# Transformer forward pass: windowed attention, retrieved experts, dilated attention, gated feed-forward

A Trainium2 kernel in Tile, and a series of changes to it. Each change is traced through the code, then its result is given.

The kernel runs 512 tokens through windowed attention with a pooling branch and sigmoid gates, an expert layer, dilated attention with spatial gating, and a gated feed-forward network. Most matmuls split each operand into a high and a low F32R part and sum three products in PSUM through `mm3`. In the expert layer the first 128 tokens use indirect gathers accumulated into `hres[:, 0, :]`, and the other 384 go through 128 dense blocks, some of whose `u` activations are computed early and parked in DRAM. Tile pools give tiles of one tag a fixed number of slots, and Tile orders engines and DMAs by the reads and writes in code order. The expert loop stands under `tc.manual_schedule()` and loads, splits and consumes its blocks a few steps apart.

## The inputs

The reference program's inputs, by name, type and shape:

~~~text
x: float32 [1, 512, 1024]
ln_mix_g: float32 [1, 1024]
w_in: float32 [1, 1024, 3840]
b_in: float32 [1, 3840]
attn_sinks: float32 [1, 16]
w_attn_up: float32 [1, 1024, 1024]
w_pool_grp: float32 [1, 4, 128, 128]
pool_scale: float32 [1, 512]
w_pool_up: float32 [1, 512, 1024]
w_o: float32 [1, 1024, 1024]
ln_ffn_g: float32 [1, 1024]
w_query: float32 [1, 1024, 2048]
sub_keys: float32 [1, 8, 2, 128, 128]
u_experts: float32 [1, 16384, 1024]
v_experts: float32 [1, 16384, 1024]
ln_final_g: float32 [1024]
positions_2: int32 [1, 512]
pre_mix_norm_2: float32 [1, 1024]
w_in_2: float32 [1, 1024, 2560]
sgu_ln_gain_2: float32 [1, 512]
sgu_ln_bias_2: float32 [1, 512]
sgu_w_spatial_2: float32 [1, 8, 128, 128]
sgu_b_spatial_2: float32 [1, 8, 128]
attn_out_norm_2: float32 [1, 512]
sgu_out_norm_2: float32 [1, 512]
w_out_2: float32 [1, 1024, 1024]
post_mix_norm_2: float32 [1, 1024]
pre_ffn_norm_2: float32 [1, 1024]
w_gate_2: float32 [1, 1024, 2816]
w_up_2: float32 [1, 1024, 2816]
w_down_2: float32 [1, 2816, 1024]
post_ffn_norm_2: float32 [1, 1024]
~~~

## The kernel

This version passes the check below. Parts that the changes do not touch are left out, as marked.

~~~python
from contextlib import ExitStack
import numpy as np
import concourse.bass as bass
import concourse.tile as tile
from concourse import mybir
from concourse._compat import with_exitstack
F32 = mybir.dt.float32
F32R = mybir.dt.float32r
BF16 = mybir.dt.bfloat16
I32 = mybir.dt.int32
U32 = mybir.dt.uint32
AF = mybir.ActivationFunctionType
OP = mybir.AluOpType
AX = mybir.AxisListType
PSUM = bass.MemoryType.PSUM
S = 512
D = 1024
NT = S // 128
ND = D // 128
NEG = -1e30
NPARK = 68
NLEAD = 3
PARKS = ((), (2, 1), (2, 2), (2, 1))
GATH = (0, 1, 3, 3)
RATE = (0.9, 2.5)
DECODE = {(1, 1): 0, (1, 4): 2, (2, 3): 3}
ON_DVE = ((), (0, 2), (0, 1, 2), (0, 1, 2))
INV_FREQ = [1.0, 0.1939227432012558, 0.03760603070259094, 0.007292664609849453,
            0.0014142135623842478, 0.00027424818836152554, 5.3182957344688475e-05, 1.0313385246263351e-05]
TWO_PI = [6.28125, 0.0019378662109375, -2.562999725341797e-06, 3.968374517882012e-09]
PI_LO = 3.1415925
def row_bcast(ap, n):
    return bass.AP(tensor=ap.tensor, offset=ap.offset, ap=[[0, 128], [1, n]])
@with_exitstack
def body(ctx: ExitStack, tc: tile.TileContext, A: dict, out: bass.AP):
    nc = tc.nc
    V, SC, PE, GP, SY = nc.vector, nc.scalar, nc.tensor, nc.gpsimd, nc.sync
    const = ctx.enter_context(tc.tile_pool(name="const", bufs=1, reuse_waits="tile"))
    sm = ctx.enter_context(tc.tile_pool(name="sm", bufs=8, reuse_waits="tile"))
    ident = const.tile([128, 128], F32, name="ident")
    b_in = const.tile([128, 30], F32, name="b_in")
    pool_scale = const.tile([128, 4], F32, name="pool_scale")
    eps = const.tile([128, 2], F32, name="eps")
    V.memset(eps[:, 0:1], 1e-5)
    V.memset(eps[:, 1:2], 1e-6)
    def sqrt_ahead(after):
        w = sm.tile([128, 1], F32, name="warm", bufs=1)
        SC.activation(w, after, AF.Square)
        SC.activation(w, w, AF.Sqrt)
    sqrt_ahead(eps[:, 0:1])
    gn = ctx.enter_context(tc.tile_pool(name="gn", bufs=2, reuse_waits="tile"))
    def gain(name):
        g = gn.tile([128, D], F32, name="gain", tag="gain")
        SY.dma_start(g, row_bcast(A[name], D))
        return g
    def f(ap):
        return ap.bitcast(F32)
    def rstd_newton(var, which):
        w = sm.tile([128, 4], F32, name="nw")
# ... lines 60 to 68 left out
    def rstd_of(ss, n, which):
        sd = sm.tile([128, 1], F32, name="sd")
        SC.activation(sd, ss, AF.Sqrt, bias=eps[:, which:which + 1], scale=1.0 / n)
        r = sm.tile([128, 1], F32, name="rs")
        V.reciprocal(r, sd)
        return r
    def sumsq(junk_pool, x, n, scale=1.0):
        junk = junk_pool.tile([128, n], BF16, name="junk", tag="junk", bufs=1)
        ss = sm.tile([128, 1], F32, name="ss")
        SC.activation(junk, x, AF.Square, scale=scale, accum_out=ss)
        return ss
    def first_half(junk_pool, y):
        ss = sumsq(junk_pool, y, 512)
        b = sm.tile([128, 1], F32, name="half")
        V.tensor_scalar(b, ss, 1.0 / D, 1e-6, op0=OP.mult, op1=OP.add)
        return b
    def rstd_halves(junk_pool, b, y):
        ss = sumsq(junk_pool, y, 512)
        sd = sm.tile([128, 1], F32, name="sd")
        SC.activation(sd, ss, AF.Sqrt, bias=b, scale=1.0 / D)
        r = sm.tile([128, 1], F32, name="rs")
        V.reciprocal(r, sd)
        return r
    def split_psum(ps, hi, lo, scale=None):
        if scale is None:
            SC.activation(hi, ps, AF.Copy)
            V.tensor_tensor(lo, ps, f(hi), op=OP.subtract)
        else:
            SC.activation(hi, ps, AF.Copy, scale=scale)
            V.scalar_tensor_tensor(lo, ps, scale, f(hi), op0=OP.mult, op1=OP.subtract)
    wps = []
    def wload(src, shape):
        pool = wps[-1]
        raw = pool.tile(shape, F32, name="wraw", tag="wraw", bufs=3)
        SY.dma_start(raw, src)
        hi = pool.tile(shape, F32R, name="whi", tag="whi")
        SC.activation(hi, raw, AF.Copy)
        lo = pool.tile(shape, F32R, name="wlo", tag="wlo")
        V.tensor_tensor(lo, raw, f(hi), op=OP.subtract)
        return hi, lo
    def mm3(ps, ah, al, bh, bl, start, stop):
        PE.matmul(ps, lhsT=ah, rhs=bh, start=start, stop=False)
        PE.matmul(ps, lhsT=ah, rhs=bl, start=False, stop=False)
        PE.matmul(ps, lhsT=al, rhs=bh, start=False, stop=stop)
    def to_feature(pst, xs_of, hi, lo, tiles=range(NT), nd=ND):
        for t in tiles:
            xs = xs_of(t)
            sl = slice(t * 128, (t + 1) * 128)
            for c in range(nd // 4):
                ps = pst.tile([128, 4, 128], F32, name="tr", tag="tr")
                for k in range(4):
                    d = 4 * c + k
                    PE.transpose(ps[:, k, :], xs[:, d * 128:(d + 1) * 128], ident)
                split_psum(ps, hi[:, 4 * c:4 * c + 4, sl], lo[:, 4 * c:4 * c + 4, sl])
    def fm_block(ps, wh, wl, xh, xl, nk):
        for k in range(nk):
            mm3(ps, wh[:, k, :], wl[:, k, :], xh[:, k, :], xl[:, k, :], k == 0, k == nk - 1)
    def halves(mm_pool, srcs, xh, xl, fill, parts=(0, 1)):
        ws = [wload(src, [128, ND, 128]) for src in srcs]
        pss = [mm_pool.tile([128, S], F32, name="mm", tag="mm") for _ in srcs]
        for part in parts:
            sl = slice(part * 256, part * 256 + 256)
            if part == parts[1]:
                fill()
            for (wh, wl), ps in zip(ws, pss):
                fm_block(ps[:, sl], wh, wl, xh[:, :, sl], xl[:, :, sl], ND)
        return pss
    def whole(x):
        return lambda k, sl: x[:, k, sl]
    def token_major(pools, wname, cols, nk, xh, xl, sink, lead=1, group=2, order=range(NT)):
        for n, c in enumerate(cols):
            pss = {t: p.tile([128, 512], F32, name="mm", tag="mm") for t, p in zip(order, pools)}
            kp0 = 0
            while kp0 < nk // 2:
                size = lead if n == 0 and kp0 == 0 else 1
                if kp0 + group >= nk // 2:
                    size = group
                kps = range(kp0, min(kp0 + size, nk // 2))
                ws = {kp: wload(A[wname][c, kp], [128, 2, 512]) for kp in kps}
                for t in order:
                    sl = slice(t * 128, (t + 1) * 128)
                    for kp in kps:
                        wh, wl = ws[kp]
                        for kk in range(2):
                            k = 2 * kp + kk
                            mm3(pss[t], xh(k, sl), xl(k, sl), wh[:, kk, :], wl[:, kk, :],
                                k == 0, k == nk - 1)
                    if kps[-1] == nk // 2 - 1:
                        sink(c, t, pss[t])
                kp0 = kps[-1] + 1
    with ExitStack() as st:
        wps.append(st.enter_context(tc.tile_pool(name="wpa", bufs=3, reuse_waits="tile")))
        ft = st.enter_context(tc.tile_pool(name="ft", bufs=1, reuse_waits="tile"))
        zq = st.enter_context(tc.tile_pool(name="zq", bufs=1, reuse_waits="tile"))
        sgp = st.enter_context(tc.tile_pool(name="sgp", bufs=1, reuse_waits="tile"))
        pmm = st.enter_context(tc.tile_pool(name="pmm", bufs=3, space=PSUM, reuse_waits="tile"))
        pst = st.enter_context(tc.tile_pool(name="pst", bufs=2, space=PSUM, reuse_waits="tile"))
        xh = ft.tile([128, ND, S], F32R, name="xh", tag="fh")
        xl = ft.tile([128, ND, S], F32R, name="xl", tag="fl")
        poh = zq.tile([128, 4, S], F32R, name="poh")
        pol = zq.tile([128, 4, S], F32R, name="pol")
        first = {}
        with ExitStack() as s1:
            wk = s1.enter_context(tc.tile_pool(name="wkn", bufs=2, reuse_waits="tile"))
            xts = []
            for t in range(NT):
                xt = wk.tile([128, D], F32, name="xt", bufs=4)
# ... lines 176 to 180 left out
            def xs_of(t):
                xt = xts[t]
                r = rstd_of(sumsq(wk, xt, D), D, 0)
                xs = wk.tile([128, D], F32, name="xs")
                V.scalar_tensor_tensor(xs, xt, r, g_mix, op0=OP.mult, op1=OP.mult)
                return xs
# ... lines 187 to 191 left out
        def zblock(blk):
            if blk in first:
                return first.pop(blk)
            wh, wl = wload(A["w_in"][blk], [128, ND, 128])
            ps = pmm.tile([128, S], F32, name="mm", tag="mm")
            fm_block(ps, wh, wl, xh, xl, ND)
            return ps
        with ExitStack() as s1:
            psc = s1.enter_context(tc.tile_pool(name="psc", bufs=1, space=PSUM, reuse_waits="tile"))
            zp = s1.enter_context(tc.tile_pool(name="zp", bufs=1, reuse_waits="tile"))
            mask = zp.tile([128, 256], F32, name="mask")
            SY.dma_start(mask, A["mask_swa"])
            sink = zp.tile([128, 16], F32, name="sink")
            SY.dma_start(sink, row_bcast(A["attn_sinks"], 16))
            recip = zp.tile([128, 4, 16], F32, name="recip")
            SY.dma_start(recip, A["pool_recip"])
            qT = zp.tile([128, 8, S], F32, name="qT")
            kT = zp.tile([128, S], F32, name="kT")
            vT = zp.tile([128, S], F32, name="vT")
            vtok = zp.tile([128, NT, 128], F32, name="vtok")
            for blk in [8, 9] + list(range(8)):
                ps = zblock(blk)
                b = b_in[:, blk:blk + 1]
                if blk < 8:
                    V.tensor_scalar(qT[:, blk, :], ps, b, 0.125, op0=OP.add, op1=OP.mult)
                else:
                    SC.activation(kT if blk == 8 else vT, ps, AF.Identity, bias=b)
            tps = pst.tile([128, 4, 128], F32, name="tr", tag="tr")
            for i in range(NT):
                PE.transpose(tps[:, i, :], vT[:, i * 128:(i + 1) * 128], ident)
            V.tensor_copy(vtok, tps)
            with ExitStack() as s2:
                wk = s2.enter_context(tc.tile_pool(name="wkp", bufs=2, reuse_waits="tile"))
                wgr = wk.tile([128, 4, 128], F32, name="wgr", bufs=1)
                SY.dma_start(wgr, A["w_pool_grp"])
                wgh = wk.tile([128, 4, 128], F32R, name="wgh", bufs=1)
                wgl = wk.tile([128, 4, 128], F32R, name="wgl", bufs=1)
                split_psum(wgr, wgh, wgl)
                for j in range(4):
                    ps = zblock(10 + j)
                    p = wk.tile([128, 16 + S], F32, name="pz")
# ... lines 233 to 235 left out
                    for lv in range(j + 1):
                        nx = wk.tile([128, 16 + S], F32, name="pw")
# ... lines 238 to 240 left out
                    ad = wk.tile([128, S], F32, name="pad", bufs=1)
# ... lines 242 to 244 left out
                    ah = wk.tile([128, S], F32R, name="pah", bufs=1)
                    al = wk.tile([128, S], F32R, name="pal", bufs=1)
                    split_psum(ad, ah, al)
                    ps = psc.tile([128, S], F32, name="sc", tag="sc", bufs=2)
                    mm3(ps, wgh[:, j, :], wgl[:, j, :], ah, al, True, True)
                    split_psum(ps, poh[:, j, :], pol[:, j, :], pool_scale[:, j:j + 1])
            att = s1.enter_context(tc.tile_pool(name="att", bufs=2, reuse_waits="tile"))
            oh = ft.tile([128, ND, S], F32R, name="oh")
            ol = ft.tile([128, ND, S], F32R, name="ol")
            for i in range(NT):
                nk = 1 if i == 0 else 2
                k0 = (i + 1 - nk) * 128
                o = att.tile([128, D], F32, name="otok", bufs=1)
                for g in range(2):
                    sl = slice(64 * g, 64 * g + 64)
                    mx = sm.tile([128, 8], F32, name="mx")
                    sb = att.tile([128, 8, 256], F32, name="sb")
                    for h in range(8):
                        if h % 2 == 0:
                            sp2 = psc.tile([128, 2, 256], F32, name="sc", tag="sc", bufs=2)
                        sp = sp2[:, h % 2]
                        PE.matmul(sp[:, :nk * 128], lhsT=qT[sl, h, i * 128:(i + 1) * 128],
                                  rhs=kT[sl, k0:k0 + nk * 128])
                        V.tensor_tensor_reduce(out=sb[:, h, :nk * 128], in0=sp[:, :nk * 128],
                                               in1=mask[:, 256 - nk * 128:], scale=1.0, scalar=-3.0e38,
                                               op0=OP.add, op1=OP.max, accum_out=mx[:, h:h + 1])
                    sk = sink[:, 8 * g:8 * g + 8]
                    m = sm.tile([128, 8], F32, name="m")
                    V.tensor_tensor(m, mx, sk, op=OP.max)
                    es = sm.tile([128, 8], F32, name="es")
                    V.tensor_tensor(es, sk, m, op=OP.subtract)
                    SC.activation(es, es, AF.Exp)
                    nm = sm.tile([128, 8], F32, name="nm")
                    V.tensor_scalar(nm, m, -1.0, None, op0=OP.mult)
                    sums = sm.tile([128, 8], F32, name="sums")
# ... lines 280 to 284 left out
                    po = psc.tile([128, 8, 64], F32, name="pv", tag="pv")
                    for hp in range(4):
                        tp = pst.tile([128, 4, 128], F32, name="tr", tag="tr")
                        pt = att.tile([128, 4, 128], F32, name="pt")
# ... lines 289 to 305 left out
                for c in range(2):
                    tp = pst.tile([128, 4, 128], F32, name="tr", tag="tr")
                    for k in range(4):
                        PE.transpose(tp[:, k, :], o[:, (4 * c + k) * 128:(4 * c + k + 1) * 128], ident)
                    split_psum(tp, oh[:, 4 * c:4 * c + 4, i * 128:(i + 1) * 128],
                               ol[:, 4 * c:4 * c + 4, i * 128:(i + 1) * 128])
            gates = []
            for c in range(8):
                for w in range(2):
                    blk = 14 + 8 * w + c
                    ps = zblock(blk)
                    s_ = sgp.tile([128, S], F32, name=f"sg{w}{c}")
                    SC.activation(s_, ps, AF.Sigmoid, bias=b_in[:, blk:blk + 1])
                    gates.append(s_)
        resid = ctx.enter_context(tc.tile_pool(name="resid", bufs=1, side="right", reuse_waits="tile"))
        hres = resid.tile([128, NT, D], F32, name="hres")
        for t in range(NT):
            SY.dma_start(hres[:, t, :], A["x"][t * 128:(t + 1) * 128, :])
        with ExitStack() as s1:
            pmx = s1.enter_context(tc.tile_pool(name="pmx", bufs=2, space=PSUM, reuse_waits="tile"))
            mh = ft.tile([128, ND, S], F32R, name="mh", tag="fh")
            ml = ft.tile([128, ND, S], F32R, name="ml", tag="fl")
            for c in range(8):
                sg = gates[2 * c:2 * c + 2]
                wh, wl = wload(A["w_attn_up"][c], [128, ND, 128])
                ps = pmm.tile([128, S], F32, name="mm", tag="mm")
                fm_block(ps, wh, wl, oh, ol, ND)
                V.tensor_tensor(sg[0], sg[0], ps, op=OP.mult)
                wh, wl = wload(A["w_pool_up"][c], [128, 4, 128])
                ps = pmm.tile([128, S], F32, name="mm", tag="mm")
# ... lines 336 to 339 left out
            def to_h(c, t, ps):
                sl = slice(c * 512, (c + 1) * 512)
                V.tensor_tensor(hres[:, t, sl], hres[:, t, sl], ps, op=OP.add)
            sqrt_ahead(sg[0][:, 0:1])
            token_major([pmm] * 3 + [pmx], "w_o", range(2), ND, whole(mh), whole(ml), to_h)
    with ExitStack() as st:
        wp = st.enter_context(tc.tile_pool(name="wpb", bufs=4, reuse_waits="tile"))
        wps.append(wp)
        dram = st.enter_context(tc.tile_pool(name="dram", bufs=1, space=bass.MemoryType.DRAM))
        hp = st.enter_context(tc.tile_pool(name="hp", bufs=4, reuse_waits="tile"))
        gt = st.enter_context(tc.tile_pool(name="gt", bufs=4, reuse_waits="tile"))
        keep = st.enter_context(tc.tile_pool(name="keep", bufs=1, reuse_waits="tile"))
        psh = st.enter_context(tc.tile_pool(name="psh", bufs=2, space=PSUM, reuse_waits="tile"))
        TD = S - 128
        TG = 16
        NG = TD // TG
        wdr = dram.tile([NG, 128, 128, TG], F32, name="wdr")
        park = dram.tile([max(NPARK, 1), 128, TD], F32, name="park")
        gff = gain("g_ffn")
        io = keep.tile([128, 128], F32, name="io")
        SY.dma_start(io, row_bcast(A["iota"], 128))
        ix = keep.tile([128, 128], I32, name="ix")
        gw0 = keep.tile([128, 128], F32, name="gw0")
        ga = keep.tile([128, 128], F32, name="ga")
        xtok = keep.tile([128, D], F32, name="xtok")
        xh = keep.tile([128, ND, S], F32R, name="x2h")
        xl = keep.tile([128, ND, S], F32R, name="x2l")
        mix = ExitStack()
        pmm = mix.enter_context(tc.tile_pool(name="pmm2", bufs=2, space=PSUM, reuse_waits="tile"))
        with ExitStack() as s1:
            wk = s1.enter_context(tc.tile_pool(name="wk2", bufs=2, reuse_waits="tile"))
            pst = s1.enter_context(tc.tile_pool(name="pst2", bufs=2, space=PSUM, side="right", reuse_waits="tile"))
            def xs_of(t):
                xt = hres[:, t, :]
                r = rstd_of(sumsq(wk, xt, D), D, 0)
                xs = xtok if t == 0 else wk.tile([128, D], F32, name="xs")
                V.scalar_tensor_tensor(xs, xt, r, gff, op0=OP.mult, op1=OP.mult)
                return xs
            with tc.high_priority():
                to_feature(pst, xs_of, xh, xl, (0, 1))
            def rest():
                with tc.high_priority():
                    to_feature(pst, xs_of, xh, xl, (2, 3))
            first = halves(pmm, [A["w_query"][0], A["w_query"][1]], xh, xl, rest)
        def h_block(n):
            uh, ul = wload(A["u_cols"][n], [128, ND, 128])
            ps = psh.tile([128, TD], F32, name="hps", tag="hps")
            fm_block(ps, uh, ul, xh[:, :, 128:], xl[:, :, 128:], ND)
            hg = hp.tile([128, TD], F32, name="hg", tag="hg")
            SC.activation(hg, ps, AF.Gelu)
            return hg
        def park_blocks():
            for n in range(NPARK):
                SY.dma_start(park[n], h_block(NLEAD + n))
                yield
        def gather_steps():
            a = ga
            for h in range(8):
                hs = slice(16 * h, 16 * h + 16)
                for s_ in range(16 * h, 16 * h + 16):
                    u = gt.tile([128, D], F32, name="gu", tag="gu")
                    GP.indirect_dma_start(out=u, out_offset=None, in_=A["u_experts"],
                                          in_offset=bass.IndirectOffsetOnAxis(ap=ix[:, s_:s_ + 1], axis=0))
                    V.tensor_tensor_reduce(out=u, in0=u, in1=xtok, scale=1.0, scalar=0.0,
                                           op0=OP.mult, op1=OP.add, accum_out=a[:, s_:s_ + 1])
                    yield
                SC.activation(a[:, hs], a[:, hs], AF.Gelu)
                V.tensor_tensor(a[:, hs], a[:, hs], gw0[:, hs], op=OP.mult)
                for s_ in range(16 * h, 16 * h + 16):
                    v = gt.tile([128, D], F32, name="gv", tag="gu")
                    GP.indirect_dma_start(out=v, out_offset=None, in_=A["v_experts"],
                                          in_offset=bass.IndirectOffsetOnAxis(ap=ix[:, s_:s_ + 1], axis=0))
                    V.scalar_tensor_tensor(hres[:, 0, :], v, a[:, s_:s_ + 1], hres[:, 0, :],
                                           op0=OP.mult, op1=OP.add)
                    yield
        parks = park_blocks()
        gathers = gather_steps()
        def spread(gen, n):
            for _ in range(n):
                next(gen, None)
        with mix as s1:
            rt = s1.enter_context(tc.tile_pool(name="rt", bufs=1, reuse_waits="tile"))
            psc = s1.enter_context(tc.tile_pool(name="psc2", bufs=2, space=PSUM, reuse_waits="tile"))
            psw = s1.enter_context(tc.tile_pool(name="psw", bufs=2, space=PSUM, reuse_waits="tile"))
            si = rt.tile([128, NT, 16, 16], U32, name="si")
            fv = rt.tile([128, NT, 8, 16], F32, name="fv")
            fi = rt.tile([128, NT, 8, 16], U32, name="fi")
            quick = ExitStack()
            rq = quick.enter_context(tc.tile_pool(name="rq", bufs=1, reuse_waits="tile"))
            sv = rq.tile([128, NT, 16, 16], F32, name="sv")
            def top16(vals, idx, src, work):
                V.max(vals[:, 0:8], src)
                V.max_index(idx[:, 0:8], vals[:, 0:8], src)
                V.match_replace(work, vals[:, 0:8], src, -3.0e38)
                V.max(vals[:, 8:16], work)
                V.max_index(idx[:, 8:16], vals[:, 8:16], work)
            for hp_ in range(16):
                if hp_ < len(first):
                    ps = first[hp_]
                else:
                    wh, wl = wload(A["w_query"][hp_], [128, ND, 128])
                    ps = pmm.tile([128, S], F32, name="mm", tag="mm")
                    fm_block(ps, wh, wl, xh, xl, ND)
                q2 = rq.tile([128, S], F32, name="q2", bufs=2)
                SC.activation(q2, ps, AF.Copy)
                sk = rq.tile([128, 128], F32, name="sk", bufs=2)
                SY.dma_start(sk, A["sub_keys"][hp_])
                ps = psc.tile([128, NT, 128], F32, name="sc", tag="sc")
                for t in range(NT):
                    PE.matmul(ps[:, t, :], lhsT=q2[:, t * 128:(t + 1) * 128], rhs=sk)
                sc = rq.tile([128, NT, 128], F32, name="rsc", bufs=3)
                SC.activation(sc, ps, AF.Copy)
                spread(parks, 1)
                for t in range(NT):
                    tmp = rq.tile([128, 128], F32, name="rtmp", bufs=2)
# ... lines 455 to 458 left out
                cand = rq.tile([128, NT, 112], F32, name="cand", bufs=2)
# ... lines 460 to 465 left out
                for t in range(NT):
                    ctmp = rq.tile([128, 112], F32, name="ctmp", bufs=2)
                    top16(fv[:, t, h, :], fi[:, t, h, :], cand[:, t, :], ctmp)
            def decode(t):
                sif = rt.tile([128, 16, 16], BF16, name="sif", bufs=2)
                V.tensor_copy(sif, si[:, t])
                fif = fi[:, t].rearrange("p h s -> p (h s)")
                over = rt.tile([128, 128], U32, name="over")
# ... lines 474 to 477 left out
                for w in range(2):
                    spread(parks, 1)
                    ab = rt.tile([128, 128], U32, name=f"ab{w}")
# ... lines 481 to 484 left out
                    abf = rt.tile([128, 128], F32, name=f"abf{w}")
                    V.tensor_copy(abf, ab)
                    eq = rt.tile([128, 8, 16, 16], BF16, name="eq", bufs=2)
# ... lines 488 to 494 left out
                    sl_ = rt.tile([128, 128], F32, name=f"sel{w}")
                    V.tensor_tensor(sl_, eqf[:, :, 0], eqf[:, :, 1], op=OP.add)
                    sel.append(sl_)
                gw = gw0 if t == 0 else rt.tile([128, 128], F32, name="gw")
# ... lines 499 to 501 left out
                gs = sm.tile([128, 8], F32, name="gs")
# ... lines 503 to 505 left out
                if t == 0:
                    ixf = rt.tile([128, 128], F32, name="ixf")
# ... lines 508 to 510 left out
                tp = psw.tile([128, 4, 128], F32, name="wps", tag="wps")
                for k, y in enumerate((sel[0], sel[1], gw)):
                    PE.transpose(tp[:, k, :], y, ident)
                sT = rt.tile([128, 3, 128], F32, name="sT", bufs=2)
                SC.activation(sT, tp[:, 0:3, :], AF.Copy)
                nT = rt.tile([128, 3, 128], F32, name="nT", bufs=2)
                SC.activation(nT, tp[:, 0:3, :], AF.Copy, scale=-1.0)
                return sT, nT
            def gate_matrix(t, q, sT, nT):
                stg = rw.tile([128, 128, TG], F32, name="stg", bufs=2)
                for c in range(TG // 8):
                    t8 = q * TG + 8 * c
                    oj = rw.tile([128, 8, 128], F32, name="oj", bufs=2)
                    V.tensor_tensor(oj, io[:, None, :].to_broadcast([128, 8, 128]),
                                    sT[:, 1, t8:t8 + 8, None].to_broadcast([128, 8, 128]), op=OP.is_equal)
                    for e in range(2):
                        pool, tag = ((psw, "wps"), (pmm, "mm"))[e]
                        ps = pool.tile([128, 4, 128], F32, name="wps", tag=tag)
                        for k in range(4):
                            tok = t8 + 4 * e + k
                            dve = k in ON_DVE[t]
                            og = rw.tile([128, 128], F32, name="og", tag="ogv" if dve else "oga", bufs=6)
# ... lines 533 to 547 left out
            rw = s1.enter_context(tc.tile_pool(name="rw", bufs=2, reuse_waits="tile"))
# ... lines 549 to 556 left out
        dn = st.enter_context(tc.tile_pool(name="dn", bufs=2, reuse_waits="tile"))
        wd = st.enter_context(tc.tile_pool(name="wd", bufs=3, reuse_waits="tile"))
        psa = st.enter_context(tc.tile_pool(name="psa", bufs=1, space=PSUM, reuse_waits="tile"))
        acc = [[psa.tile([128, 512], F32, name=f"acc{t}{c}") for c in range(2)] for t in range(3)]
        def parked(n):
            return NLEAD <= n < NLEAD + NPARK
        raws, spl, hgs, hws, wts = {}, {}, {}, {}, {}
        def dload(kind, n):
            if n >= 128:
                return
            if kind == "u":
                if parked(n):
                    hg = hp.tile([128, TD], F32, name="hg", tag="hg")
                    SY.dma_start(hg, park[n - NLEAD])
                    hgs[n] = hg
                    return
                pool, src = wp, A["u_cols"][n].rearrange("p k j -> p (k j)")
            else:
                pool, src = wd, A["v_experts"][n * 128:(n + 1) * 128, :]
            raw = pool.tile([128, D], F32, name="wraw", tag="wraw", bufs=3)
            SY.dma_start(raw, src)
            raws[kind, n] = raw
        def dsplit(kind, n):
            if n >= 128 or (kind == "u" and parked(n)):
                return
            pool = wp if kind == "u" else wd
            raw = raws.pop((kind, n))
            hi = pool.tile([128, D], F32R, name="whi", tag="whi")
            SC.activation(hi, raw, AF.Copy)
            lo = pool.tile([128, D], F32R, name="wlo", tag="wlo")
            V.tensor_tensor(lo, raw, f(hi), op=OP.subtract)
            spl[kind, n] = hi, lo
        def wtile(g):
            if g < 16:
                wt = dn.tile([128, NG, 8, TG], F32, name="wt")
                SY.dma_start(wt, wdr[:, :, 8 * g:8 * g + 8, :].rearrange("g j i t -> j g i t"))
                wts[g] = wt
        def h_stage(n):
            if n >= 128:
                return
            if not parked(n):
                uh, ul = [y.rearrange("p (k j) -> p k j", k=ND) for y in spl.pop(("u", n))]
                ps = psh.tile([128, TD], F32, name="hps", tag="hps")
                fm_block(ps, uh, ul, xh[:, :, 128:], xl[:, :, 128:], ND)
                hg = hp.tile([128, TD], F32, name="hg", tag="hg")
                SC.activation(hg, ps, AF.Gelu)
            else:
                hg = hgs.pop(n)
            hw = dn.tile([128, TD], F32, name="hw")
            V.tensor_tensor(hw.rearrange("p (g t) -> p g t", g=NG), hg.rearrange("p (g t) -> p g t", g=NG),
                            wts[n // 8][:, :, n % 8, :], op=OP.mult)
            hh = dn.tile([128, TD], F32R, name="hh", bufs=4)
            hl = dn.tile([128, TD], F32R, name="hl", bufs=4)
            split_psum(hw, hh, hl)
            hws[n] = hh, hl
        tail = {}
        def v_stage(n):
            hh, hl = hws.pop(n)
            vh, vl = spl.pop(("v", n))
            if n >= 125:
                tail[n] = hh, hl, vh, vl
            for t in range(3 if n < 125 else 0):
                sl = slice(t * 128, (t + 1) * 128)
                for c in range(2):
                    cs = slice(c * 512, (c + 1) * 512)
                    mm3(acc[t][c], hh[:, sl], hl[:, sl], vh[:, cs], vl[:, cs], n == 0, n == 127)
        with tc.manual_schedule():
# ... lines 624 to 631 left out
            for m in range(2):
                dsplit("v", m)
            for m in range(NLEAD):
                h_stage(m)
            done = 0
            for n in range(128):
                if n % 8 == 0:
                    wtile(n // 8 + 1)
                dload("v", n + 3)
                if n + 3 > NLEAD:
                    dload("u", n + 3)
                if n + 2 >= NLEAD:
                    dsplit("u", n + 2)
                dsplit("v", n + 2)
                want = int(min(n + 1, 71) * RATE[0] + max(n - 70, 0) * RATE[1])
                spread(gathers, (want - done) // 2)
                if n + 1 >= NLEAD:
                    h_stage(n + 1)
                v_stage(n)
                spread(gathers, want - done - (want - done) // 2)
                done = want
            for t in range(3):
                sl = slice(t * 128, (t + 1) * 128)
                for n in range(125, 128):
                    hh, hl, vh, vl = tail[n]
# ... lines 657 to 664 left out
    with ExitStack() as st:
        wps.append(st.enter_context(tc.tile_pool(name="wpc", bufs=4, reuse_waits="tile")))
        def xs_norm(wk, t, g):
            xt = hres[:, t, :]
            r = rstd_of(sumsq(wk, xt, D), D, 1)
            xs = wk.tile([128, D], F32, name="xs")
            V.scalar_tensor_tensor(xs, xt, r, g, op0=OP.mult, op1=OP.mult)
            return xs
        with ExitStack() as s2:
            ft = s2.enter_context(tc.tile_pool(name="ft3", bufs=1, side="right", reuse_waits="tile"))
            tk = s2.enter_context(tc.tile_pool(name="tk3", bufs=1, side="right", reuse_waits="tile"))
            wk = s2.enter_context(tc.tile_pool(name="wk3", bufs=2, side="right", reuse_waits="tile"))
            pmm = s2.enter_context(tc.tile_pool(name="pmm3", bufs=4, space=PSUM, reuse_waits="tile"))
            pst = s2.enter_context(tc.tile_pool(name="pst3", bufs=2, space=PSUM, reuse_waits="tile"))
            psc = s2.enter_context(tc.tile_pool(name="psc3", bufs=1, space=PSUM, reuse_waits="tile"))
            mask = tk.tile([128, 512], F32, name="mask_d")
            SY.dma_start(mask, A["mask_dil"])
            wsT = tk.tile([128, 8, 128], F32, name="wsT")
# ... lines 683 to 685 left out
            bsp = tk.tile([128, 8], F32, name="bsp")
            SY.dma_start(bsp, A["b_sp"])
            pos_i = tk.tile([128, NT], I32, name="pos_i")
            SY.dma_start(pos_i, A["positions"])
            pos = tk.tile([128, NT], F32, name="pos")
            V.tensor_copy(pos, pos_i)
            ang = tk.tile([128, NT, 8], F32, name="ang")
            for j in range(8):
                V.tensor_scalar(ang[:, :, j], pos, INV_FREQ[j], None, op0=OP.mult)
            kk = tk.tile([128, NT, 8], F32, name="kk")
# ... lines 696 to 701 left out
            sin = tk.tile([128, NT, 1, 8], F32, name="sin")
            cos = tk.tile([128, NT, 1, 8], F32, name="cos")
            SC.activation(sin[:, :, 0, :], ang, AF.Sin)
            an = tk.tile([128, NT, 8], F32, name="an")
# ... lines 706 to 709 left out
            xh = ft.tile([128, ND, S], F32R, name="x3h", tag="xh")
            xl = ft.tile([128, ND, S], F32R, name="x3l", tag="xl")
            with tc.tile_pool(name="wkx", bufs=2, reuse_waits="tile") as wkx:
                gfin = gain("ln_final_g")
                gpre = gain("g_pre2")
                def xs_final(t):
                    xt = hres[:, t, :]
                    r = rstd_of(sumsq(wkx, xt, D), D, 0)
                    V.scalar_tensor_tensor(xt, xt, r, gfin, op0=OP.mult, op1=OP.mult)
                    return xs_norm(wkx, t, gpre)
                to_feature(pst, xs_final, xh, xl)
            gln = gain("g_ln2")
            qk_T = [tk.tile([128, 4, S], F32, name=f"qkT{w}", tag=f"qkT{w}") for w in range(2)]
            va = tk.tile([128, NT, 512], F32, name="va")
            gu = tk.tile([128, NT, 512], F32, name="gu")
            gv = tk.tile([128, NT, 512], F32, name="gv")
            s3 = s2.enter_context(ExitStack())
            att = s3.enter_context(tc.tile_pool(name="att3", bufs=2, reuse_waits="tile"))
            def proj(c, t, ps):
                if c < 2:
                    q = wk.tile([128, 8, 64], F32, name="qtok", tag="qtok")
                    SC.activation(q, ps.rearrange("p (h d) -> p h d", h=8), AF.Copy,
                                  scale=0.125 if c == 0 else 1.0)
                    x1, x2 = q[:, :, 0:8], q[:, :, 8:16]
                    cb = cos[:, t].to_broadcast([128, 8, 8])
                    sb_ = sin[:, t].to_broadcast([128, 8, 8])
                    r1 = wk.tile([128, 8, 8], F32, name="r1", bufs=1)
                    r2 = wk.tile([128, 8, 8], F32, name="r2", bufs=1)
                    r3 = wk.tile([128, 8, 8], F32, name="r3", bufs=1)
                    r4 = wk.tile([128, 8, 8], F32, name="r4", bufs=1)
                    V.tensor_tensor(r1, x1, cb, op=OP.mult)
                    V.tensor_tensor(r2, x2, sb_, op=OP.mult)
                    V.tensor_tensor(r3, x2, cb, op=OP.mult)
                    V.tensor_tensor(r4, x1, sb_, op=OP.mult)
                    V.tensor_tensor(x1, r1, r2, op=OP.subtract)
                    V.tensor_tensor(x2, r3, r4, op=OP.add)
                    tp = pst.tile([128, 4, 128], F32, name="tr", tag="tr")
                    qf = q.rearrange("p h d -> p (h d)")
                    for k in range(4):
                        PE.transpose(tp[:, k, :], qf[:, k * 128:(k + 1) * 128], ident)
                    V.tensor_copy(qk_T[c][:, :, t * 128:(t + 1) * 128], tp)
                elif c == 2:
                    SC.activation(va[:, t, :], ps, AF.Copy)
                elif c == 3:
                    SC.activation(gu[:, t, :], ps, AF.Gelu)
                    V.tensor_tensor(gu[:, t, :], gu[:, t, :], gv[:, t, :], op=OP.mult)
                    half_feature(gu[:, t, :], t, 4)
                else:
                    y = gv[:, t, :]
                    SC.activation(y, ps, AF.Gelu)
                    st_ = sm.tile([128, 6], F32, name="bst")
                    V.bn_stats(st_, y)
                    ag = sm.tile([128, 2], F32, name="bag")
                    V.bn_aggr(ag, st_)
                    r = rstd_newton(ag[:, 1:2], 0)
                    V.tensor_scalar(y, y, ag[:, 0:1], r, op0=OP.subtract, op1=OP.mult)
                    V.tensor_tensor(y, y, gln[:, :512], op=OP.mult)
                    V.tensor_tensor(y, y, gln[:, 512:], op=OP.add)
            token_major([pmm] * 4, "w_in_2", (0, 1), ND, whole(xh), whole(xl), proj, lead=2)
            ch = [ft.tile([128, 4, S], F32R, name="ca")]
            cl = [ft.tile([128, 4, S], F32R, name="cb")]
            gcat = gain("g_cat2")
            def half_feature(y, t, k0):
                xs = wk.tile([128, 512], F32, name="xs2", tag="qtok")
                if k0 == 0:
                    r = rstd_newton(sumsq(wk, y, 512, 512 ** -0.5), 1)
                else:
                    r = rstd_of(sumsq(wk, y, 512), 512, 1)
                V.scalar_tensor_tensor(xs, y, r, gcat[:, k0 * 128:k0 * 128 + 512], op0=OP.mult, op1=OP.mult)
                ps = pst.tile([128, 4, 128], F32, name="tr", tag="tr")
                for k in range(4):
                    PE.transpose(ps[:, k, :], xs[:, k * 128:(k + 1) * 128], ident)
                sl = slice(t * 128, (t + 1) * 128)
                split_psum(ps, ch[k0 // 4][:, :, sl], cl[k0 // 4][:, :, sl])
            def scores(t):
                N = (t + 1) * 128
                sb = att.tile([128, 8, 512 if t % 2 else 384], F32, name="sb", tag=f"sb{t % 2}", bufs=1)
                mx = sm.tile([128, 8], F32, name="mx")
                for h in range(8):
                    sl = slice(64 * (h % 2), 64 * (h % 2) + 64)
                    sp = psc.tile([128, 512], F32, name="sc", tag="sc")
                    PE.matmul(sp[:, :N], lhsT=qk_T[0][sl, h // 2, t * 128:(t + 1) * 128], rhs=qk_T[1][sl, h // 2, :N])
                    V.tensor_tensor_reduce(out=sb[:, h, :N], in0=sp[:, :N], in1=mask[:, 512 - N:], scale=1.0,
                                           scalar=-3.0e38, op0=OP.add, op1=OP.max, accum_out=mx[:, h:h + 1])
                nm = sm.tile([128, 8], F32, name="nm")
                V.tensor_scalar(nm, mx, -1.0, None, op0=OP.mult)
                sums = sm.tile([128, 8], F32, name="sums")
                for h in range(8):
                    SC.activation(sb[:, h, :N], sb[:, h, :N], AF.Exp, bias=nm[:, h:h + 1],
                                  accum_out=sums[:, h:h + 1])
                V.reciprocal(sums, sums)
                return sb, sums
            def values(t, sb, sums):
                nk = t + 1
                o = att.tile([128, 512], F32, name="otok", bufs=1)
                po = psc.tile([128, 8, 64], F32, name="pv", tag="pv")
                for h in range(8):
                    tp = pst.tile([128, 4, 128], F32, name="tr", tag="tr")
                    for k in range(nk):
                        PE.transpose(tp[:, k, :], sb[:, h, k * 128:(k + 1) * 128], ident)
                    pt = att.tile([128, 4, 128], F32, name="pt")
                    if h % 2:
                        SC.activation(pt[:, :nk, :], tp[:, :nk, :], AF.Copy)
                    else:
                        V.tensor_copy(pt[:, :nk, :], tp[:, :nk, :])
                    for k in range(nk):
                        PE.matmul(po[:, h, :], lhsT=pt[:, k, :], rhs=va[:, k, h * 64:(h + 1) * 64],
                                  start=(k == 0), stop=(k == nk - 1))
                V.tensor_tensor(o.rearrange("p (h d) -> p h d", h=8), po,
                                sums[:, :, None].to_broadcast([128, 8, 64]), op=OP.mult)
                half_feature(o, t, 0)
            def spatial():
                for g in range(8):
                    ps = psc.tile([128, NT, 64], F32, name="sc", tag="sc")
                    sl = slice(64 * g, 64 * g + 64)
                    PE.matmul(ps, lhsT=wsT[:, g, :], rhs=gv[:, :, sl])
                    SC.activation(gv[:, :, sl], ps, AF.Identity, bias=bsp[:, g:g + 1])
            got = {3: scores(3)}
            token_major([pmm] * 4, "w_in_2", (2,), ND, whole(xh), whole(xl), proj)
            got[2] = scores(2)
            values(3, *got[3])
            token_major([pmm] * 4, "w_in_2", (4,), ND, whole(xh), whole(xl), proj)
# ... lines 832 to 834 left out
            values(1, *got[1])
            values(0, *got[0])
            spatial()
            ch.append(tk.tile([128, 4, S], F32R, name="cc", tag="qkT0"))
            cl.append(tk.tile([128, 4, S], F32R, name="cd", tag="qkT1"))
            token_major([pmm] * 4, "w_in_2", (3,), ND, whole(xh), whole(xl), proj)
            s3.close()
            gpm = gain("post_mix")
            gpf = gain("g_pf2")
            yt = ft.tile([128, NT, D], F32, name="yt", tag="xh")
            x4 = st.enter_context(tc.tile_pool(name="x4", bufs=1, reuse_waits="tile"))
            x4h = x4.tile([128, ND, S], F32R, name="x4h", tag="x4h")
            x4l = x4.tile([128, ND, S], F32R, name="x4l")
# ... lines 848 to 865 left out
            sg01 = gn.tile([128, 2, S], F32, name="sg01", tag="gain")
# ... lines 867 to 869 left out
        with ExitStack() as s2:
            wk = s2.enter_context(tc.tile_pool(name="wk4", bufs=2, reuse_waits="tile"))
            ft = s2.enter_context(tc.tile_pool(name="ft4", bufs=1, reuse_waits="tile"))
            pmm = s2.enter_context(tc.tile_pool(name="pmm4", bufs=8, space=PSUM, reuse_waits="tile"))
            def fblock(w, c):
                wh, wl = wload(A[w][c], [128, ND, 128])
                ps = pmm.tile([128, S], F32, name="mm", tag="mm")
                fm_block(ps, wh, wl, x4h, x4l, ND)
                return ps
            gpf = gain("post_ffn")
            fh = ft.tile([128, 22, S], F32R, name="fh")
            fl = ft.tile([128, 22, S], F32R, name="fl")
            for c in range(22):
                if c < 2:
                    sg = sg01[:, c, :]
                else:
                    ps = fblock("w_gate", c)
                    sg = wk.tile([128, S], F32, name="sg")
# ... lines 888 to 891 left out
            yf = x4.tile([128, NT, D], F32, name="yf", tag="x4h")
# ... lines 893 to 905 left out
def _cols(w):
    k, n = w.shape
    return np.ascontiguousarray(w.reshape(k // 128, 128, n // 128, 128).transpose(2, 1, 0, 3))
def _rows(w):
    k, n = w.shape
    return np.ascontiguousarray(w.reshape(k // 256, 2, 128, n // 512, 512).transpose(3, 0, 2, 1, 4))
def _part(v):
    return np.ascontiguousarray(v.reshape(-1, 128).T)
def prepare(I):
    I = {k: np.asarray(v) for k, v in I.items()}
    A = {}
# ... lines 917 to 961 left out
def kernel(**inputs):
# ... lines 963 to 966 left out
    for name, a in prepare(inputs).items():
        arrays[f"in_{name}_dram"] = a
        aps[name] = nc.dram_tensor(f"in_{name}_dram", a.shape, mybir.dt.from_np(a.dtype), kind="ExternalInput").ap()
    out = nc.dram_tensor("out_0_dram", (S, D), F32, kind="ExternalOutput").ap()
# ... lines 971 to 975 left out
~~~

## The check

Each version is built for the chip and then run in the instruction-level simulator with its race detector on. The run must end, and the outputs must be finite and agree with the reference within bounds. A version can fail by a data race (a PSUM bank conflict among them), a semaphore race, a deadlock, NaN or inf, wrong values, a read of memory that it has not written, or a refusal by the build. The simulator fills memory that was never written with NaN and refuses most reads of bytes that still belong to an earlier tile. Tile gives a tile its slot at its first write; tiles of one tag take their slots in the order in which the code first writes them, while other ready work may be reordered; a deadlock over slots is found when the kernel is built.

## Change 1, to the kernel above

~~~diff
--- before.py
+++ after.py
@@ -20,9 +20,11 @@
 NEG = -1e30
 NPARK = 68
 NLEAD = 3
+PARKED = [n for n in range(NLEAD, 128)
+          if (n + 1 - NLEAD) * NPARK // (128 - NLEAD) > (n - NLEAD) * NPARK // (128 - NLEAD)]
 PARKS = ((), (2, 1), (2, 2), (2, 1))
 GATH = (0, 1, 3, 3)
-RATE = (0.9, 2.5)
+RATE = (0.74, 2.6)
 DECODE = {(1, 1): 0, (1, 4): 2, (2, 3): 3}
 ON_DVE = ((), (0, 2), (0, 1, 2), (0, 1, 2))
 INV_FREQ = [1.0, 0.1939227432012558, 0.03760603070259094, 0.007292664609849453,
@@ -389,8 +391,8 @@
             SC.activation(hg, ps, AF.Gelu)
             return hg
         def park_blocks():
-            for n in range(NPARK):
-                SY.dma_start(park[n], h_block(NLEAD + n))
+            for k, n in enumerate(PARKED):
+                SY.dma_start(park[k], h_block(n))
                 yield
         def gather_steps():
             a = ga
@@ -559,7 +561,7 @@
         psa = st.enter_context(tc.tile_pool(name="psa", bufs=1, space=PSUM, reuse_waits="tile"))
         acc = [[psa.tile([128, 512], F32, name=f"acc{t}{c}") for c in range(2)] for t in range(3)]
         def parked(n):
-            return NLEAD <= n < NLEAD + NPARK
+            return n in PARKED
         raws, spl, hgs, hws, wts = {}, {}, {}, {}, {}
         def dload(kind, n):
             if n >= 128:
@@ -567,7 +569,7 @@
             if kind == "u":
                 if parked(n):
                     hg = hp.tile([128, TD], F32, name="hg", tag="hg")
-                    SY.dma_start(hg, park[n - NLEAD])
+                    SY.dma_start(hg, park[PARKED.index(n)])
                     hgs[n] = hg
                     return
                 pool, src = wp, A["u_cols"][n].rearrange("p k j -> p (k j)")
@@ -633,7 +635,7 @@
                 dsplit("v", m)
             for m in range(NLEAD):
                 h_stage(m)
-            done = 0
+            done, want = 0, 0.0
             for n in range(128):
                 if n % 8 == 0:
                     wtile(n // 8 + 1)
@@ -643,13 +645,14 @@
                 if n + 2 >= NLEAD:
                     dsplit("u", n + 2)
                 dsplit("v", n + 2)
-                want = int(min(n + 1, 71) * RATE[0] + max(n - 70, 0) * RATE[1])
-                spread(gathers, (want - done) // 2)
+                want += RATE[0 if parked(n) else 1]
+                due = int(want) - done
+                done += due
+                spread(gathers, due // 2)
                 if n + 1 >= NLEAD:
                     h_stage(n + 1)
                 v_stage(n)
-                spread(gathers, want - done - (want - done) // 2)
-                done = want
+                spread(gathers, due - due // 2)
             for t in range(3):
                 sl = slice(t * 128, (t + 1) * 128)
                 for n in range(125, 128):
~~~

The change parks 68 `u` blocks spread evenly over 3 to 127 instead of a contiguous run, indexes `park` through `PARKED`, and paces the gathers per block. Two things are to be checked: whether block 3, now unparked, gets its `wraw` tile loaded and split without exceeding that tag's three slots, and whether the interleaved `hg` tiles of `dload` and `h_stage` fit `hp`'s four slots in order.

With m = n - 3, the list keeps n where `(m + 1) * 68 // 125` exceeds `m * 68 // 125`: 68 of 125 values, the first being 4. In the kernel above `h_stage(3)` pops `hgs[3]`, filled only by `dload("u", 3)`, while the loop's guard `n + 3 > NLEAD` starts at block 4. That call therefore precedes the loop and now writes a fourth `wraw`. Its slot comes free through `dsplit("u", 0)`, which needs nothing of block 3. Iteration 1 splits block 3, iteration 2 uses it; later only raws n + 2 and n + 3 are live, so three slots suffice.

Iteration n first writes a parked `hg` for n + 3, then `h_stage(n + 1)` frees its tile or writes one of its own. Live tiles belong to n + 1, n + 2 and n + 3, at most three of four, and none waits for a later one.

`park[k]` is written from `PARKED[k]` and read through `PARKED.index(n)`. The gathers keep their count: 68 × 0.74 + 60 × 2.6 and 71 × 0.9 + 57 × 2.5 both truncate to 206.

Verdict: it passes the check.

Result: the version passed the check.

## Change 2, to the kernel above

This one passes the check and is taken as given; a later change starts from it.

~~~diff
--- before.py
+++ after.py
@@ -310,19 +310,24 @@
                     split_psum(tp, oh[:, 4 * c:4 * c + 4, i * 128:(i + 1) * 128],
                                ol[:, 4 * c:4 * c + 4, i * 128:(i + 1) * 128])
             gates = []
-            for c in range(8):
+            def gate(pool, c):
                 for w in range(2):
                     blk = 14 + 8 * w + c
                     ps = zblock(blk)
-                    s_ = sgp.tile([128, S], F32, name=f"sg{w}{c}")
+                    s_ = pool.tile([128, S], F32, name=f"sg{w}{c}")
                     SC.activation(s_, ps, AF.Sigmoid, bias=b_in[:, blk:blk + 1])
                     gates.append(s_)
+            for c in range(4):
+                gate(sgp, c)
         resid = ctx.enter_context(tc.tile_pool(name="resid", bufs=1, side="right", reuse_waits="tile"))
         hres = resid.tile([128, NT, D], F32, name="hres")
         for t in range(NT):
             SY.dma_start(hres[:, t, :], A["x"][t * 128:(t + 1) * 128, :])
         with ExitStack() as s1:
             pmx = s1.enter_context(tc.tile_pool(name="pmx", bufs=2, space=PSUM, reuse_waits="tile"))
+            sgq = s1.enter_context(tc.tile_pool(name="sgq", bufs=1, reuse_waits="tile"))
+            for c in range(4, 8):
+                gate(sgq, c)
             mh = ft.tile([128, ND, S], F32R, name="mh", tag="fh")
             ml = ft.tile([128, ND, S], F32R, name="ml", tag="fl")
             for c in range(8):
~~~

## Change 3, on top of change 1

~~~diff
--- before.py
+++ after.py
@@ -207,17 +207,29 @@
             SY.dma_start(sink, row_bcast(A["attn_sinks"], 16))
             recip = zp.tile([128, 4, 16], F32, name="recip")
             SY.dma_start(recip, A["pool_recip"])
-            qT = zp.tile([128, 8, S], F32, name="qT")
+            qs = [zp.tile([128, 8, S], F32R, name=f"qs{g}") for g in range(2)]
+            kk = gn.tile([128, 2, S], F32R, name="kk", tag="gain")
+            kl = gn.tile([128, 2, S], F32R, name="kl", tag="gain")
+            own = (slice(0, 64), slice(64, 128))
             kT = zp.tile([128, S], F32, name="kT")
             vT = zp.tile([128, S], F32, name="vT")
             vtok = zp.tile([128, NT, 128], F32, name="vtok")
             for blk in [8, 9] + list(range(8)):
                 ps = zblock(blk)
                 b = b_in[:, blk:blk + 1]
-                if blk < 8:
-                    V.tensor_scalar(qT[:, blk, :], ps, b, 0.125, op0=OP.add, op1=OP.mult)
-                else:
+                if blk >= 8:
                     SC.activation(kT if blk == 8 else vT, ps, AF.Identity, bias=b)
+                for g in range(2):
+                    me, other = own[g], own[1 - g]
+                    if blk < 8:
+                        q = qs[g][me, blk, :]
+                        SC.activation(q, ps[me], AF.Identity, bias=b[me])
+                        V.scalar_tensor_tensor(qs[g][other, blk, :], ps[me], b[me], f(q), op0=OP.add, op1=OP.subtract)
+                    elif blk == 8:
+                        for rows in (me, other):
+                            SC.activation(kk[rows, g, :], kT[me], AF.Copy, scale=0.125)
+                            V.scalar_tensor_tensor(kl[rows, g, :], kT[me], 0.125, f(kk[me, g, :]),
+                                                   op0=OP.mult, op1=OP.subtract)
             tps = pst.tile([128, 4, 128], F32, name="tr", tag="tr")
             for i in range(NT):
                 PE.transpose(tps[:, i, :], vT[:, i * 128:(i + 1) * 128], ident)
@@ -265,8 +277,10 @@
                         if h % 2 == 0:
                             sp2 = psc.tile([128, 2, 256], F32, name="sc", tag="sc", bufs=2)
                         sp = sp2[:, h % 2]
-                        PE.matmul(sp[:, :nk * 128], lhsT=qT[sl, h, i * 128:(i + 1) * 128],
-                                  rhs=kT[sl, k0:k0 + nk * 128])
+                        ks = slice(k0, k0 + nk * 128)
+                        qi = qs[g][:, h, i * 128:(i + 1) * 128]
+                        PE.matmul(sp[:, :nk * 128], lhsT=qi, rhs=kk[:, g, ks], start=True, stop=False)
+                        PE.matmul(sp[:, :nk * 128], lhsT=qi, rhs=kl[:, g, ks], start=False, stop=True)
                         V.tensor_tensor_reduce(out=sb[:, h, :nk * 128], in0=sp[:, :nk * 128],
                                                in1=mask[:, 256 - nk * 128:], scale=1.0, scalar=-3.0e38,
                                                op0=OP.add, op1=OP.max, accum_out=mx[:, h:h + 1])
@@ -312,19 +326,24 @@
                     split_psum(tp, oh[:, 4 * c:4 * c + 4, i * 128:(i + 1) * 128],
                                ol[:, 4 * c:4 * c + 4, i * 128:(i + 1) * 128])
             gates = []
-            for c in range(8):
+            def gate(pool, c):
                 for w in range(2):
                     blk = 14 + 8 * w + c
                     ps = zblock(blk)
-                    s_ = sgp.tile([128, S], F32, name=f"sg{w}{c}")
+                    s_ = pool.tile([128, S], F32, name=f"sg{w}{c}")
                     SC.activation(s_, ps, AF.Sigmoid, bias=b_in[:, blk:blk + 1])
                     gates.append(s_)
+            for c in range(4):
+                gate(sgp, c)
         resid = ctx.enter_context(tc.tile_pool(name="resid", bufs=1, side="right", reuse_waits="tile"))
         hres = resid.tile([128, NT, D], F32, name="hres")
         for t in range(NT):
             SY.dma_start(hres[:, t, :], A["x"][t * 128:(t + 1) * 128, :])
         with ExitStack() as s1:
             pmx = s1.enter_context(tc.tile_pool(name="pmx", bufs=2, space=PSUM, reuse_waits="tile"))
+            sgq = s1.enter_context(tc.tile_pool(name="sgq", bufs=1, reuse_waits="tile"))
+            for c in range(4, 8):
+                gate(sgq, c)
             mh = ft.tile([128, ND, S], F32R, name="mh", tag="fh")
             ml = ft.tile([128, ND, S], F32R, name="ml", tag="fl")
             for c in range(8):
@@ -561,7 +580,7 @@
         psa = st.enter_context(tc.tile_pool(name="psa", bufs=1, space=PSUM, reuse_waits="tile"))
         acc = [[psa.tile([128, 512], F32, name=f"acc{t}{c}") for c in range(2)] for t in range(3)]
         def parked(n):
-            return n in PARKED
+            return NLEAD <= n < NLEAD + NPARK
         raws, spl, hgs, hws, wts = {}, {}, {}, {}, {}
         def dload(kind, n):
             if n >= 128:
@@ -569,7 +588,7 @@
             if kind == "u":
                 if parked(n):
                     hg = hp.tile([128, TD], F32, name="hg", tag="hg")
-                    SY.dma_start(hg, park[PARKED.index(n)])
+                    SY.dma_start(hg, park[n - NLEAD])
                     hgs[n] = hg
                     return
                 pool, src = wp, A["u_cols"][n].rearrange("p k j -> p (k j)")
~~~

The change computes the first attention's scores from split F32R operands `qs`, `kk` and `kl`, moves half the gates to `sgq`, and makes `parked` and the park load use a contiguous range. Two things are to be checked: whether `park[n - NLEAD]` holds block `n` as `park_blocks` wrote it, and whether `kk` and `kl` can hold both `gain` slots from their first write to their last read.

`park_blocks` still runs `for k, n in enumerate(PARKED)` and stores `h_block(n)` in `park[k]`. `PARKED` starts at 4, because block 3 gives 1 * 68 // 125 = 0, and it rises strictly, so `PARKED[k]` is at least k + 4. The loader now treats 3 to 70 as parked and reads `park[n - NLEAD]`: block 3 gets `park[0]`, which holds block 4, and block 70 gets `park[67]`, which holds block 127. Not one of the 68 rows matches. `h_stage(n)` multiplies the foreign activations by `wts[n // 8][:, :, n % 8, :]`, and `v_stage(n)` multiplies that by the `v` rows of block n.

`kk` and `kl` are 4 KiB each, the size of a `gain` tile, and `gn` has two slots. `g_mix` is read by `xs_of` to make `xh`, which block 8's `zblock` needs before `kk` is written. The next printed call, `gff = gain("g_ffn")`, stands after the last score matmul, and its DMA waits for a release. That place holds.

Every DMA is ordered and all memory is written, but tokens 128 to 511 accumulate wrong expert outputs for 68 blocks.

Verdict: it gives wrong values.

Result: the version gave wrong values.

~~~text
output 0 (1, 512, 1024): relative error 1.811e-01 (under 2e-2 is asked for); farthest at (0, 171, 536): 1.6217639446258545 for -0.5455406904220581
~~~

## Change 4, on top of change 2

This one passes the check and is taken as given; later changes start from it.

~~~diff
--- before.py
+++ after.py
@@ -20,9 +20,11 @@
 NEG = -1e30
 NPARK = 68
 NLEAD = 3
+PARKED = [n for n in range(NLEAD, 128)
+          if (n + 1 - NLEAD) * NPARK // (128 - NLEAD) > (n - NLEAD) * NPARK // (128 - NLEAD)]
 PARKS = ((), (2, 1), (2, 2), (2, 1))
 GATH = (0, 1, 3, 3)
-RATE = (0.9, 2.5)
+RATE = (0.74, 2.6)
 DECODE = {(1, 1): 0, (1, 4): 2, (2, 3): 3}
 ON_DVE = ((), (0, 2), (0, 1, 2), (0, 1, 2))
 INV_FREQ = [1.0, 0.1939227432012558, 0.03760603070259094, 0.007292664609849453,
@@ -205,17 +207,29 @@
             SY.dma_start(sink, row_bcast(A["attn_sinks"], 16))
             recip = zp.tile([128, 4, 16], F32, name="recip")
             SY.dma_start(recip, A["pool_recip"])
-            qT = zp.tile([128, 8, S], F32, name="qT")
+            qs = [zp.tile([128, 8, S], F32R, name=f"qs{g}") for g in range(2)]
+            kk = gn.tile([128, 2, S], F32R, name="kk", tag="gain")
+            kl = gn.tile([128, 2, S], F32R, name="kl", tag="gain")
+            own = (slice(0, 64), slice(64, 128))
             kT = zp.tile([128, S], F32, name="kT")
             vT = zp.tile([128, S], F32, name="vT")
             vtok = zp.tile([128, NT, 128], F32, name="vtok")
             for blk in [8, 9] + list(range(8)):
                 ps = zblock(blk)
                 b = b_in[:, blk:blk + 1]
-                if blk < 8:
-                    V.tensor_scalar(qT[:, blk, :], ps, b, 0.125, op0=OP.add, op1=OP.mult)
-                else:
+                if blk >= 8:
                     SC.activation(kT if blk == 8 else vT, ps, AF.Identity, bias=b)
+                for g in range(2):
+                    me, other = own[g], own[1 - g]
+                    if blk < 8:
+                        q = qs[g][me, blk, :]
+                        SC.activation(q, ps[me], AF.Identity, bias=b[me])
+                        V.scalar_tensor_tensor(qs[g][other, blk, :], ps[me], b[me], f(q), op0=OP.add, op1=OP.subtract)
+                    elif blk == 8:
+                        for rows in (me, other):
+                            SC.activation(kk[rows, g, :], kT[me], AF.Copy, scale=0.125)
+                            V.scalar_tensor_tensor(kl[rows, g, :], kT[me], 0.125, f(kk[me, g, :]),
+                                                   op0=OP.mult, op1=OP.subtract)
             tps = pst.tile([128, 4, 128], F32, name="tr", tag="tr")
             for i in range(NT):
                 PE.transpose(tps[:, i, :], vT[:, i * 128:(i + 1) * 128], ident)
@@ -263,8 +277,10 @@
                         if h % 2 == 0:
                             sp2 = psc.tile([128, 2, 256], F32, name="sc", tag="sc", bufs=2)
                         sp = sp2[:, h % 2]
-                        PE.matmul(sp[:, :nk * 128], lhsT=qT[sl, h, i * 128:(i + 1) * 128],
-                                  rhs=kT[sl, k0:k0 + nk * 128])
+                        ks = slice(k0, k0 + nk * 128)
+                        qi = qs[g][:, h, i * 128:(i + 1) * 128]
+                        PE.matmul(sp[:, :nk * 128], lhsT=qi, rhs=kk[:, g, ks], start=True, stop=False)
+                        PE.matmul(sp[:, :nk * 128], lhsT=qi, rhs=kl[:, g, ks], start=False, stop=True)
                         V.tensor_tensor_reduce(out=sb[:, h, :nk * 128], in0=sp[:, :nk * 128],
                                                in1=mask[:, 256 - nk * 128:], scale=1.0, scalar=-3.0e38,
                                                op0=OP.add, op1=OP.max, accum_out=mx[:, h:h + 1])
@@ -394,8 +410,8 @@
             SC.activation(hg, ps, AF.Gelu)
             return hg
         def park_blocks():
-            for n in range(NPARK):
-                SY.dma_start(park[n], h_block(NLEAD + n))
+            for k, n in enumerate(PARKED):
+                SY.dma_start(park[k], h_block(n))
                 yield
         def gather_steps():
             a = ga
@@ -564,7 +580,7 @@
         psa = st.enter_context(tc.tile_pool(name="psa", bufs=1, space=PSUM, reuse_waits="tile"))
         acc = [[psa.tile([128, 512], F32, name=f"acc{t}{c}") for c in range(2)] for t in range(3)]
         def parked(n):
-            return NLEAD <= n < NLEAD + NPARK
+            return n in PARKED
         raws, spl, hgs, hws, wts = {}, {}, {}, {}, {}
         def dload(kind, n):
             if n >= 128:
@@ -572,7 +588,7 @@
             if kind == "u":
                 if parked(n):
                     hg = hp.tile([128, TD], F32, name="hg", tag="hg")
-                    SY.dma_start(hg, park[n - NLEAD])
+                    SY.dma_start(hg, park[PARKED.index(n)])
                     hgs[n] = hg
                     return
                 pool, src = wp, A["u_cols"][n].rearrange("p k j -> p (k j)")
@@ -638,7 +654,7 @@
                 dsplit("v", m)
             for m in range(NLEAD):
                 h_stage(m)
-            done = 0
+            done, want = 0, 0.0
             for n in range(128):
                 if n % 8 == 0:
                     wtile(n // 8 + 1)
~~~

## Change 5, on top of change 4

~~~diff
--- before.py
+++ after.py
@@ -664,13 +664,14 @@
                 if n + 2 >= NLEAD:
                     dsplit("u", n + 2)
                 dsplit("v", n + 2)
-                want = int(min(n + 1, 71) * RATE[0] + max(n - 70, 0) * RATE[1])
-                spread(gathers, (want - done) // 2)
+                want += RATE[0 if parked(n) else 1]
+                due = int(want) - done
+                done += due
+                spread(gathers, due // 2)
                 if n + 1 >= NLEAD:
                     h_stage(n + 1)
                 v_stage(n)
-                spread(gathers, want - done - (want - done) // 2)
-                done = want
+                spread(gathers, due - due // 2)
             for t in range(3):
                 sl = slice(t * 128, (t + 1) * 128)
                 for n in range(125, 128):
@@ -740,15 +741,16 @@
                     return xs_norm(wkx, t, gpre)
                 to_feature(pst, xs_final, xh, xl)
             gln = gain("g_ln2")
-            qk_T = [tk.tile([128, 4, S], F32, name=f"qkT{w}", tag=f"qkT{w}") for w in range(2)]
+            qt = tk.tile([128, NT, 512], F32, name="qt", tag="qkT0")
+            ks = tk.tile([128, 8, S], F32R, name="ks", tag="qkT1")
+            own = (slice(0, 64), slice(64, 128))
             va = tk.tile([128, NT, 512], F32, name="va")
-            gu = tk.tile([128, NT, 512], F32, name="gu")
-            gv = tk.tile([128, NT, 512], F32, name="gv")
             s3 = s2.enter_context(ExitStack())
             att = s3.enter_context(tc.tile_pool(name="att3", bufs=2, reuse_waits="tile"))
             def proj(c, t, ps):
                 if c < 2:
-                    q = wk.tile([128, 8, 64], F32, name="qtok", tag="qtok")
+                    q = qt[:, t, :] if c == 0 else wk.tile([128, 512], F32, name="qtok", tag="qtok")
+                    q = q.rearrange("p (h d) -> p h d", h=8)
                     SC.activation(q, ps.rearrange("p (h d) -> p h d", h=8), AF.Copy,
                                   scale=0.125 if c == 0 else 1.0)
                     x1, x2 = q[:, :, 0:8], q[:, :, 8:16]
@@ -764,17 +766,23 @@
                     V.tensor_tensor(r4, x1, sb_, op=OP.mult)
                     V.tensor_tensor(x1, r1, r2, op=OP.subtract)
                     V.tensor_tensor(x2, r3, r4, op=OP.add)
-                    tp = pst.tile([128, 4, 128], F32, name="tr", tag="tr")
-                    qf = q.rearrange("p h d -> p (h d)")
-                    for k in range(4):
-                        PE.transpose(tp[:, k, :], qf[:, k * 128:(k + 1) * 128], ident)
-                    V.tensor_copy(qk_T[c][:, :, t * 128:(t + 1) * 128], tp)
+                    if c == 1:
+                        tp = pst.tile([128, 4, 128], F32, name="tr", tag="tr")
+                        qf = q.rearrange("p h d -> p (h d)")
+                        for k in range(4):
+                            PE.transpose(tp[:, k, :], qf[:, k * 128:(k + 1) * 128], ident)
+                        cols = slice(t * 128, (t + 1) * 128)
+                        for g in range(2):
+                            hi = ks[own[g], g::2, cols]
+                            SC.activation(hi, tp[own[g]], AF.Copy)
+                            V.tensor_tensor(ks[own[1 - g], g::2, cols], tp[own[g]], f(hi), op=OP.subtract)
                 elif c == 2:
                     SC.activation(va[:, t, :], ps, AF.Copy)
                 elif c == 3:
-                    SC.activation(gu[:, t, :], ps, AF.Gelu)
-                    V.tensor_tensor(gu[:, t, :], gu[:, t, :], gv[:, t, :], op=OP.mult)
-                    half_feature(gu[:, t, :], t, 4)
+                    gu = wk.tile([128, 512], F32, name="gu2", tag="qtok")
+                    SC.activation(gu, ps, AF.Gelu)
+                    V.tensor_tensor(gu, gu, gv[:, t, :], op=OP.mult)
+                    half_feature(gu, t, 4)
                 else:
                     y = gv[:, t, :]
                     SC.activation(y, ps, AF.Gelu)
@@ -806,10 +814,19 @@
                 N = (t + 1) * 128
                 sb = att.tile([128, 8, 512 if t % 2 else 384], F32, name="sb", tag=f"sb{t % 2}", bufs=1)
                 mx = sm.tile([128, 8], F32, name="mx")
+                tp = pst.tile([128, 4, 128], F32, name="tr", tag="tr")
+                for k in range(4):
+                    PE.transpose(tp[:, k, :], qt[:, t, k * 128:(k + 1) * 128], ident)
+                qh = wk.tile([128, 8, 128], F32R, name="qh", bufs=1)
+                ql = wk.tile([128, 8, 128], F32R, name="ql", bufs=1)
+                for g in range(2):
+                    for rows in own:
+                        SC.activation(qh[rows, g::2, :], tp[own[g]], AF.Copy)
+                        V.tensor_tensor(ql[rows, g::2, :], tp[own[g]], f(qh[own[g], g::2, :]), op=OP.subtract)
                 for h in range(8):
-                    sl = slice(64 * (h % 2), 64 * (h % 2) + 64)
                     sp = psc.tile([128, 512], F32, name="sc", tag="sc")
-                    PE.matmul(sp[:, :N], lhsT=qk_T[0][sl, h // 2, t * 128:(t + 1) * 128], rhs=qk_T[1][sl, h // 2, :N])
+                    PE.matmul(sp[:, :N], lhsT=qh[:, h, :], rhs=ks[:, h, :N], start=True, stop=False)
+                    PE.matmul(sp[:, :N], lhsT=ql[:, h, :], rhs=ks[:, h, :N], start=False, stop=True)
                     V.tensor_tensor_reduce(out=sb[:, h, :N], in0=sp[:, :N], in1=mask[:, 512 - N:], scale=1.0,
                                            scalar=-3.0e38, op0=OP.add, op1=OP.max, accum_out=mx[:, h:h + 1])
                 nm = sm.tile([128, 8], F32, name="nm")
@@ -849,15 +866,17 @@
             token_major([pmm] * 4, "w_in_2", (2,), ND, whole(xh), whole(xl), proj)
             got[2] = scores(2)
             values(3, *got[3])
-            token_major([pmm] * 4, "w_in_2", (4,), ND, whole(xh), whole(xl), proj)
             got[1] = scores(1)
             values(2, *got[2])
             got[0] = scores(0)
+            gv = tk.tile([128, NT, 512], F32, name="gv", tag="qkT0")
+            token_major([pmm] * 4, "w_in_2", (4,), ND, whole(xh), whole(xl), proj)
             values(1, *got[1])
             values(0, *got[0])
             spatial()
-            ch.append(tk.tile([128, 4, S], F32R, name="cc", tag="qkT0"))
-            cl.append(tk.tile([128, 4, S], F32R, name="cd", tag="qkT1"))
+            cc = tk.tile([128, 2, 4, S], F32R, name="cc", tag="qkT1")
+            ch.append(cc[:, 0])
+            cl.append(cc[:, 1])
             token_major([pmm] * 4, "w_in_2", (3,), ND, whole(xh), whole(xl), proj)
             s3.close()
             gpm = gain("post_mix")
~~~

The change paces the gathers per block and computes the second attention's scores from split F32R operands, with `gv` and `cc` reusing the slots of `qt` and `ks`. Two things are to be checked: whether `scores` writes `qh[own[g], g::2, :]` before each subtraction into `ql` that reads it, and whether `gv` takes the `qkT0` slot only after the last read of `qt`.

`own` is `(slice(0, 64), slice(64, 128))`, and `for rows in own` takes rows 0 to 63 first for both values of `g`. With g = 0 the first pass writes `qh[0:64, 0::2, :]`, and both subtractions read those rows. With g = 1 the first pass writes `qh[0:64, 1::2, :]`, but its subtraction reads `f(qh[own[g], g::2, :])`, which is rows 64 to 127 of the odd heads. Only the second pass writes them. Tile orders a read behind writes that the code makes earlier; this write comes later and is held behind the read instead. `qh` is a fresh tile in every call, so `scores(3)`, the first, already reads bytes that `qh` has never written.

After `proj` has rotated it in place, `qt` is read only by the transposes in `scores(3)`, `scores(2)`, `scores(1)` and `scores(0)`, all coded before `gv` is made. `gv` shares tag `qkT0` with `bufs=1` and is first written by the Gelu for c = 4, so it waits for them. That place holds.

The simulator refuses the read of `qh`; on a chip, `ql` would subtract leftover data and spoil the odd heads' scores.

Verdict: it reads memory that it has not written, or goes out of bounds.

Result: the version read memory that it had not written, or went out of bounds.

~~~text
RuntimeError: Attempt to read data for sbuf tensor qh_16372 (id: 2827) accessed memory that's potentially conflicting with
  - x2h_2917 (line 386, id: 353)
~~~
